# A change to a kernel

A Trainium2 kernel in Tile. Each change is traced through the code before it is run; then its result is given, and at the end why.

## The inputs

From the reference program:

~~~python
D_MODEL = 1024
BATCH = 1
SEQ = 512
DEPTH = 2
CHUNK = 64
RMS_EPS = 1e-6
DN_WIDTH = D_MODEL // 2
DN_DHEAD = 128
DN_HEADS = DN_WIDTH // DN_DHEAD
DN_CONV = 4
SA_WIDTH = D_MODEL // 4
SA_DHEAD = 64
SA_HEADS = SA_WIDTH // SA_DHEAD
SA_DKV = SA_DHEAD
IDX_HEADS = 4
IDX_DHEAD = 64
IDX_TOPK_MAX = 256
Q_BLOCK = 128
HG_WIDTH = D_MODEL // 4
HG_DHEAD = 64
HG_HEADS = HG_WIDTH // HG_DHEAD
D_MIX = DN_WIDTH + SA_WIDTH + HG_WIDTH
D_FF = 2816
FFN_CONV = 3
SPLIT_SIZES = (DN_WIDTH, DN_WIDTH, DN_WIDTH, DN_WIDTH, DN_HEADS, DN_HEADS,
               SA_WIDTH, SA_DKV, SA_DKV, IDX_HEADS * IDX_DHEAD, IDX_DHEAD, IDX_HEADS,
               HG_WIDTH, HG_WIDTH, HG_WIDTH, HG_WIDTH)
D_IN = sum(SPLIT_SIZES)
SPLIT_POINTS = tuple(int(p) for p in np.cumsum(SPLIT_SIZES)[:-1])
HEAD_DIM = 64
LRU_WIDTH = D_MODEL // 2
LRU_BLOCKS = LRU_WIDTH // HEAD_DIM
SB_HEADS = D_MODEL // 256
FOX_HEADS = D_MODEL // 256
SB_WIDTH = SB_HEADS * HEAD_DIM
CONV_WIDTH = 4
LRU_C = 8.0
def setup_inputs(seed=0):
    out = dict(first_inputs(seed))
    for name, value in second_inputs(seed + 1).items():
        if name != "x":
            out[name + "_2"] = value
    return out
def setup_inputs(seed=0):
    import zlib
    import numpy as np
    out = dict(_drawn_inputs(seed))
    spreads = {}
    factors = {'hg_lb': 7.337,
     'hg_norm': 2.996,
     'b_fgate_2': 34.216,
     'conv_b_2': 2.889,
     'b_rgate_2': 57.214,
     'b_igate_2': 32.888,
     'g_qk_2': 3.513}
    for name, (base, spread) in spreads.items():
        noise = np.random.default_rng([zlib.crc32(name.encode()), seed]).standard_normal(out[name].shape)
        drawn = base * np.exp(spread * noise) if base else spread * noise
        out[name] = __import__('jax').numpy.asarray(drawn.astype(out[name].dtype))
    for name, factor in factors.items():
        out[name] = (out[name] * factor).astype(out[name].dtype)
    return out
~~~

## The kernel

This version passes the check below. Parts that the changes do not touch are left out, as marked.

~~~python
from contextlib import ExitStack, contextmanager
import numpy as np
import concourse.bass as bass
import concourse.tile as tile
from concourse import mybir
F32 = mybir.dt.float32
F32R = mybir.dt.float32r
I32 = mybir.dt.int32
AF = mybir.ActivationFunctionType
ALU = mybir.AluOpType
AX = mybir.AxisListType
PSUM = bass.MemoryType.PSUM
MUL, ADD, SUB, MAX, MIN = ALU.mult, ALU.add, ALU.subtract, ALU.max, ALU.min
D, S, FF = 1024, 512, 2816
KD = D // 128
# ... lines 16 to 19 left out
ALL = slice(0, 512)
HALVES = (slice(0, 256), slice(256, 512))
# ... lines 22 to 40 left out
TOKC2 = 516
def constants():
# ... lines 43 to 48 left out
    for b in (1, 2, 4, 8, 16, 32):
        c1.append(one((ph // (2 * b) == f64 // (2 * b)) & (ph % (2 * b) < b) & (f64 % (2 * b) >= b)))
    c1.append(np.where((p < 64) & (f >= 64), NEG, 0.0).astype(np.float32))
# ... lines 52 to 54 left out
    c2.append(np.concatenate([one(np.broadcast_to(p == h, (128, 128))) for h in range(4)], 1))
# ... lines 56 to 63 left out
UNC, FBC = 2.09, 1.0
# ... lines 65 to 74 left out
ATB = ("dn", "dn", "cx")
HFF = ([(f"g{d}", 1) for d in range(8)], [(f"g{d}", 1, 1) for d in range(8, 12)])
CLK = {"A": 10.94, "B": 55.01, "C": 60.87, "G": 117.0, "D": 49.46}
def build(tc, a, out, layers=(0, 1), blocks=(1, 2), parts=None, dbg=None):
# ... lines 79 to 101 left out
    psum = ent(tc.tile_pool(name="psum", bufs=1, space=PSUM, reuse_waits="tile"))
    drp = ent(tc.tile_pool(name="drp", bufs=1, space=bass.MemoryType.DRAM))
    def tt(o, x, y, op):
        return V.tensor_tensor(o, x, y, op=op)
    def ts(o, x, s1, op0, s2=None, op1=None):
        if op1 is None:
            return V.tensor_scalar(o, x, s1, None, op0=op0)
        return V.tensor_scalar(o, x, s1, s2, op0=op0, op1=op1)
    def stt(o, x, s, y, op0, op1):
        return V.scalar_tensor_tensor(o, x, s, y, op0=op0, op1=op1)
    def act(o, x, f, **kw):
        return A.activation(o, x, f, **kw)
    def mm(o, l, r, start=True, stop=True, **kw):
        return PE.matmul(o, l, r, start=start, stop=stop, **kw)
    def bc(x, n):
        return x.unsqueeze(len(x.shape)).to_broadcast([*x.shape, n])
    def dump(name, ap):
        if dbg is not None and name in dbg:
            nc.sync.dma_start(dbg[name], ap)
    state = {"x": "dram"}
    @contextmanager
    def phase(name, **banks):
        with tc.tile_pool(name=name, bufs=2, reuse_waits="tile") as R:
            free = list(range(8))
            state["banks"] = {t: [free.pop(0) for _ in range(n)] for t, n in banks.items()}
            state["turn"] = [4, 5, 6, 7, 0, 1, 2, 3]
            yield R
    def bank(b, name):
        return psum.tile([128, 512], F32, tag=f"b{b}", name=name)
    def pst(tag="cx", name="ps"):
        turn = state["banks"][tag]
        turn.append(turn.pop(0))
        return bank(turn[-1], name)
    def pbig():
        state["turn"].append(state["turn"].pop(0))
        return bank(state["turn"][-1], "psl")
    def weave(*chains):
        q = [[t, i, g] for i, (t, g) in enumerate(chains)]
        while q:
            e = min(q)
            try:
                e[0] += next(e[2])
            except StopIteration:
                q.remove(e)
    ident = pers.tile([128, 128], F32, name="ident")
    ones = pers.tile([128, 1], F32, name="ones")
    V.memset(ones, 1.0)
    eps = pers.tile([128, 1], F32, name="eps")
    V.memset(eps, EPS)
    col = {}
    for b, n in ((1, N1C), (2, N2C)):
        for l in layers:
            t = pers.tile([128, n], F32, name=f"col{b}{l}")
            if b == 1 and l == layers[0]:
                with tc.high_priority(offset=2 * WPRI):
                    nc.sync.dma_start(t, a[f"cols{b}"][l])
            else:
                nc.sync.dma_start(t, a[f"cols{b}"][l])
            col[b, l] = t
    def c1(l, n, i=0, w=1):
        return col[1, l][:, C1[n] + i:C1[n] + i + w]
    def c2(l, n, i=0, w=1):
        return col[2, l][:, C2[n] + i:C2[n] + i + w]
    def split_w(src, shape_n, tiles=None, ahead=WPRI):
        with tc.high_priority(offset=WPRI):
            st = wp.tile([128, WBLK * 128], F32, name="wst", bufs=3)
            nc.sync.dma_start(st[:, :shape_n].rearrange("p (k c) -> p k c", k=src.shape[1]), src)
        with tc.high_priority(offset=ahead):
            hi, lo = tiles or [wp.tile([128, WBLK * 128], F32R, name=n, bufs=2) for n in ("whi", "wlo")]
            act(hi[:, :shape_n], st[:, :shape_n], AF.Copy)
            eng = G if state.get("mixer") else V
            eng.tensor_tensor(lo[:, :shape_n], st[:, :shape_n], hi[:, :shape_n].bitcast(F32), op=SUB)
        return hi, lo
    def lin(ps, blocks_, xs, order=None):
        n = sum(kt for _, kt, _ in blocks_)
        i = 0
        for k0, kt, src in blocks_:
            hi, lo = src if isinstance(src, tuple) else split_w(src, kt * 128)
            for q in order or range(kt):
                xh, xl = xs[k0 + q]
                w1, w2 = hi[:, q * 128:(q + 1) * 128], lo[:, q * 128:(q + 1) * 128]
                mm(ps, w1, xh, start=i == 0, stop=False)
                mm(ps, w1, xl, start=False, stop=False)
# ... lines 185 to 193 stand in the diff
            for j in range(4):
                t = slice(j * 128, (j + 1) * 128)
                for q in range(kt):
                    k = k0 + q
                    xh, xl = xs[k]
                    w1, w2 = hi[:, q * n:(q + 1) * n], lo[:, q * n:(q + 1) * n]
                    o = pss[j][:, :n]
# ... lines 201 to 206 stand in the diff
        return H[d][:, 0], H[d][:, 1]
    def split(hl, x, cols=slice(None)):
        act(hl[0][:, cols], x, AF.Copy)
        tt(hl[1][:, cols], x, hl[0][:, cols].bitcast(F32), SUB)
    class Sum:
        def __init__(self, pool, tags):
            self.pool, self.tags, self.acc, self.seen = pool, tags, None, set()
        def slot(self, c=ALL):
            (tag, bufs), (tag2, bufs2) = self.tags
            if self.acc is None:
                self.acc = self.pool.tile([128, 512], F32, tag=tag, name="sum", bufs=bufs)
            new = {0, 256} if c == ALL else {c.start}
            self.first = not self.seen & new
            self.seen |= new
            if self.first:
                return self.acc[:, c]
            self.q = self.pool.tile([128, 512], F32, tag=tag2, name="sq", bufs=bufs2)
            return self.q[:, c]
        def put(self, c=ALL, eng=V):
            if not self.first:
                eng.tensor_tensor(self.acc[:, c], self.acc[:, c], self.q[:, c], op=ADD)
        def cols(self, ps, col, c=ALL):
            n = (c.stop - c.start) // 128
            for j in range(n):
                mm(ps[:, col + j:col + j + 1], self.acc[:, c.start + j * 128:c.start + (j + 1) * 128], ones,
                   start=col + j == 0, stop=False, skip_group_check=True)
            return ps[:, col:col + n]
    def rstd(v):
        n = v.shape[1]
        r = sm.tile([128, 4], F32, name="nr")
        act(r[:, :n], v, AF.Sqrt, scale=1.0 / D, bias=eps)
        r2 = sm.tile([128, 4], F32, name="nr2")
        V.reciprocal(r2[:, :n], r[:, :n])
        return r2[:, :n]
    def row_of(r, t, c=ALL):
        pr = pst(name="psr")
        n = r.shape[1]
        for j in range(n):
            PE.transpose(pr[:, j * 128:(j + 1) * 128], r[:, j:j + 1].to_broadcast([128, 128]), ident)
        V.tensor_copy(t[:, c], pr[:, :n * 128])
        return t
    def new_row(name):
        return rowp.tile([128, 512], F32, name=name)
    def rsqrt(v, n):
        t = sm.tile([128, 32], I32, name="rqi")
        y = sm.tile([128, 32], F32, name="rqy")
        w = sm.tile([128, 32], F32, name="rqw")
        t, y, w = t[:, :n], y[:, :n], w[:, :n]
        ts(t, v.bitcast(I32), 1, ALU.logical_shift_right)
        ts(y.bitcast(I32), t, -1.0, MUL, float(0x5F3759DF), ADD)
        for _ in range(3):
            stt(w, v, -0.5, y, MUL, MUL)
            tt(w, w, y, MUL)
            stt(y, w, 1.5, y, ADD, MUL)
        return y
    def blocks_up(w, nt):
        return [(0, KD, w[nt])]
    def blocks_down(w, nt):
        return [(k0, kt, w[nt][:, k0:k0 + kt]) for k0, kt in ((0, 8), (8, 7), (15, 7))]
    def make_h(nxt, d, x, row, pool, tags, c=ALL):
        hl = new_h(d)
        hi, lo, x, row = hl[0][:, c], hl[1][:, c], x[:, c], row[:, c]
        if nxt[0] == "f1":
            g = c1(nxt[1], "gf_pre", d)
            act(hi, x, AF.Copy, scale=g)
            stt(lo, x, g, hi.bitcast(F32), MUL, SUB)
            return
        tags.append(tags.pop(0))
        t = pool.tile([128, 512], F32, tag=tags[-1][0], name="ht", bufs=tags[-1][1])[:, c]
        if nxt[0] == "m1":
            stt(t, x, c1(nxt[1], "g_pre", d), row, MUL, MUL)
            split((hi, lo), t)
        else:
            l, j = nxt[1:]
            stt(t, x, mod(l, j, 1, d), row, MUL, MUL)
            act(hi, t, AF.Identity, bias=mod(l, j, 0, d))
            stt(lo, t, mod(l, j, 0, d), hi.bitcast(F32), ADD, SUB)
    def warm(x=ones):
        dummy = sm.tile([128, 1], F32, name="dummy")
        act(dummy, x[:, :1], AF.Sqrt)
    def leave1(pool, l, full, tail, mgs, xs, tags, hts, nxt):
        yy, zz, xz = (Sum(pool, t) for t in tags)
        def take(d, ps, c):
# ... lines 290 to 292 left out
            stt(xz.slot(c), ps, g, xs[d][:, c], MUL, MUL)
# ... lines 294 to 305 left out
        def rows(i):
            c, ss = HALVES[i], new[:, 2 * i:2 * i + 2]
# ... lines 308 to 319 left out
        def update(i):
            c = HALVES[i]
            for d in range(KD):
                G.tensor_tensor(mgs[d][:, c], mgs[d][:, c], rbrow[:, c], op=MUL)
                tt(xs[d][:, c], xs[d][:, c], mgs[d][:, c], ADD)
                if nxt is None:
                    nc.sync.dma_start(out[:, d, c], xs[d][:, c])
                else:
                    make_h(nxt, d, xs[d], row, pool, hts[0], c)
                yield 1.0
        overlap(range(KD - nt, KD), part, take, rows, update, nxt, heads(pool, hts[1]))
        return xs, [new_h(d) for d in range(KD)], row
    class Mixed:
# ... lines 333 to 335 left out
        def products(self, i):
            c = HALVES[i]
# ... lines 338 to 343 left out
        def finish(self, xs, nxt, hws):
# ... lines 345 to 348 left out
            def update(i):
                c = HALVES[i]
                row_of(rstd(self.yy.cols(pst(name="psn"), 0, c)), rbrow, c)
                yield 2.0
                for d in range(KD):
                    (V if d % 2 else G).tensor_tensor(mgs[i][d], mgs[i][d], rbrow[:, c], op=MUL)
                    tt(xs[d][:, c], xs[d][:, c], mgs[i][d], ADD)
                    if nxt is None:
                        nc.sync.dma_start(out[:, d, c], xs[d][:, c])
                    else:
                        make_h(nxt, d, xs[d], row, pool, (), c)
                    yield 1.0
            def squares(i):
                c = HALVES[i]
                xx = Sum(pool, self.tags[1 + i])
                for d in range(KD):
                    act(xx.slot(c), xs[d][:, c], AF.Square)
# ... lines 366 to 375 left out
            state["head"] = head.pss
            return xs, [new_h(d) for d in range(KD)], row
    def turn_from(n):
        state["turn"] = [(n + i) % 8 for i in range(8)]
    def overlap(ds, part, take, rows, update, nxt, hws, early=False, lag=ROWC, half=0):
        head = Head(nxt, hws) if early else None
        def tail(i):
            for d in ds:
                ps = yield from part(d, HALVES[i])
                take(d, ps, HALVES[i])
        if not half:
            weave((0.0, tail(0)))
        weave((0.0, tail(1)), *([(RLAG, rows(0))] if not half else []))
# ... lines 389 to 393 left out
        state["head"] = head.pss
    def heads(pool, tags):
        tiles = [None] * (4 - sum(n for _, _, n in tags) // 2)
# ... lines 397 to 399 left out
    class Head:
        def __init__(self, nxt, tiles):
            self.srcs = self.pss = None
# ... lines 403 to 413 left out
            self.pss = [bank(b, "psl") for b in range(4)]
# ... lines 415 to 417 left out
        def some(self, i, t=0):
            c = HALVES[i]
            for k in range(KD if self.pss else 0):
                xh, xl = (x[:, c] for x in new_h(k))
                w = slice(k * 128, (k + 1) * 128)
                for n in (t, t + 1):
                    ps, (hi, lo) = self.pss[n], self.parts[n]
# ... lines 425 to 428 left out
    class Leave2:
        def __init__(self, pool, l, j, xs, tags, hts, nxt):
            self.pool, self.l, self.j, self.xs, self.hts, self.nxt = pool, l, j, xs, hts, nxt
            self.xx, self.row = Sum(pool, tags), new_row("row")
        def take(self, d, ps, c):
            x = self.xs[d][:, c]
# ... lines 435 to 440 left out
        def rows(self, i):
            c = HALVES[i]
# ... lines 443 to 446 left out
        def update(self, i):
            for d in range(KD if self.nxt else 0):
                make_h(self.nxt, d, self.xs[d], self.row, self.pool, self.hts[0], HALVES[i])
                yield 1.0
        def end(self, ds, part, early=False, half=0):
            overlap(ds, part, self.take, self.rows, self.update, self.nxt, heads(self.pool, self.hts[1]), early, half=half)
            return self.xs, [new_h(d) for d in range(KD)], self.row
    def twice(w):
        held = {}
        def blocks(d, c):
            if c == HALVES[0] or d < KD - 2:
# ... lines 458 to 460 left out
    def halves(blocks_of, xs, last, order=None):
        held, pss = {}, {}
        def part(d, c):
            if d not in held:
                held[d] = [(k0, kt, split_w(src, kt * 128, t)) for (k0, kt, src), t in zip(blocks_of(d), last[len(held)])]
                pss[d] = pbig()
            ps = pss[d][:, c]
            seq = [(w, k0, q) for k0, kt, w in held[d] for q in order or range(kt)]
            for i, ((hi, lo), k0, q) in enumerate(seq):
                xh, xl = (x[:, c] for x in xs[k0 + q])
# ... lines 471 to 477 left out
    def ffn1(l, xs, hs, rb, nxt):
        with phase(f"f1_{l}", mm=6, cx=2) as R:
# ... lines 480 to 482 left out
            for j in range(NF):
# ... lines 484 to 486 left out
                for nt, ps in up_pair(wu, j, hs):
# ... lines 488 to 493 left out
                    y.append(c)
# ... lines 495 to 498 left out
                gs.append((g[:, 0], g[:, 1]))
# ... lines 500 to 505 left out
            tags = [((f"acc{i}", 1), ("sqx", 1) if i == 2 else ("sq", 2)) for i in range(3)]
            return leave1(R, l, down, (2, halves(lambda d: blocks_down(wd, d), gs, held3())), mgs, xs,
# ... lines 508 to 513 left out
    def up_pair(w, j, hs):
        for i, nt in enumerate((j, NF + j)):
            yield nt, lin(pbig(), blocks_up(w, nt), hs) if j > 1 else state["head"][2 * j + i]
    def mix1(l, xs, hs, rb, nxt):
        with phase(f"m1_{l}", **M1B) as R:
            return mix1_in(l, xs, hs, nxt, R)
    def mix1_in(l, xs, hs, nxt, R):
# ... lines 521 to 524 left out
        kc = {}
        for n, w in (("upto", 128), ("after", 128), ("cbias", 128), ("id", 64), ("l0", 64), ("l1", 64), ("l2", 64),
                     ("l3", 64), ("l4", 64), ("l5", 64), ("first", 128)):
            kc[n] = KC[:, o:o + w]
# ... lines 529 to 531 left out
        if state["x"] == "sbuf":
            xd = drp.tile([128, KD, 512], F32, name=f"xd{l}")
            for d in range(KD):
                nc.sync.dma_start(xd[:, d], xs[d])
# ... lines 536 to 538 left out
        def proj(nt):
            return lin(pst("mm", "psl"), blocks_up(wt, nt), hs)
        N1 = R.tile([128, 4, TOKC], F32, name="n1", bufs=1)
        def tokens():
            pss = [pst(t, "pst") for t in ("mm", "mm", "cx", "dn")]
            lin_tok(pss, a["w1n"][l], 0, TOKC, TOKC, hs)
            for j in range(4):
                act(N1[:, j], pss[j][:, :TOKC], AF.Copy)
# ... lines 547 to 562 left out
        def dsa_scores():
            wis = R.tile([128, 4, 4], F32, name="wis", bufs=1)
            ts(wis, N1[:, :, 328:332], 0.0625, MUL)
            for blk in TOPO:
                n = 128 * (blk + 1)
                w = R.tile([128, n], F32, name=f"sc{blk}", bufs=1)
                for t in range(2):
                    pss = pair(sa["qi"][t], blk, sa["ki"], n, "cx")
                    for h, ps in zip((2 * t, 2 * t + 1), pss):
# ... lines 572 to 581 left out
            sa["b", 0] = kc["first"]
        def dsa_top():
            for blk in TOPO:
                w = sa["w", blk]
                for _ in range(16):
# ... lines 587 to 592 left out
        def dsa_q():
            sa["q"] = []
            for t in range(2):
                q = R.tile([128, 512], F32, tag=f"qi{t}", name=f"bq{t}", bufs=1)
                act(q, proj(BQ0 + t), AF.Copy, scale=0.125)
                sa["q"].append(q)
                yield 5.2
        def dsa_attend(t, blk):
# ... lines 601 to 603 left out
            pss = pair(sa["q"][t], blk, sa["k"], n, ATB[0])
            pp = [softmax(R, ps, n, sa["b", blk][:, :n], X[:, hh] if t else ("dt", 2)) for hh, ps in enumerate(pss)]
# ... lines 606 to 613 left out
        def dn_gates():
# ... lines 615 to 635 left out
            ls = (kc["upto"], kc["after"], ones.to_broadcast([128, 128]))
# ... lines 637 to 658 left out
        def dn_head(h):
# ... lines 660 to 667 left out
            for i in range(2):
                pn = pst("dn")
                for j in range(4):
                    PE.transpose(pn[:, blk(j)], kq[:, 1 - i, blk(j)], ident)
                    sq = R.tile([128, 128], F32, name="osq", bufs=2)
                    act(sq, pn[:, blk(j)], AF.Square, accum_out=v8[:, 4 * i + j:4 * i + j + 1])
# ... lines 674 to 690 left out
            tt(dS, dS, kc["cbias"].unsqueeze(1).to_broadcast([128, 4, 128]), ADD)
# ... lines 692 to 714 left out
            pq = pst("dn")
            for j in range(4):
                mm(pq[:, blk(j)], kq[:, 0, blk(j)], kq[:, 1, blk(j)])
            tt(MQ[p][:, hh], pq.rearrange("p (j c) -> p j c", c=128), dS, MUL)
# ... lines 719 to 727 left out
        def dn_inverse(p):
# ... lines 729 to 735 left out
            tt(U, MT, rep8(kc["l0"]), MUL)
            stt(U, U, -1.0, rep8(kc["id"]), MUL, ADD)
            V.transpose(flat(T), flat(U))
            for lv in range(1, 6):
                tt(N, MT, rep8(kc[f"l{lv}"]), MUL)
# ... lines 741 to 770 left out
        def dn_scan(p):
            st = None
            hs = (2 * p, 2 * p + 1)
            for j in range(4):
# ... lines 775 to 781 left out
                r = [dn["vb", h][:, j] for h in hs]
                if j:
                    for i, o in ((0, pu), (1, po)):
                        for hh, h in enumerate(hs):
                            mm(o[hh], KQ[h][:, i, blk(j)], st[:, hh])
                    rt = R.tile([128, 2, 128], F32, tag="dr", name="dr", bufs=1)
                    for hh, h in enumerate(hs):
                        stt(rt[:, hh], pu[hh], CC[h][:, 1, j:j + 1], r[hh], MUL, ADD)
                        r[hh] = rt[:, hh]
                    for hh, h in enumerate(hs):
# ... lines 792 to 795 left out
                if j < 3:
                    for hh, h in enumerate(hs):
# ... lines 798 to 800 left out
                if j < 3:
                    s2 = R.tile([128, 2, 128], F32, name=f"dS{p}", bufs=2)
                    for hh, h in enumerate(hs):
# ... lines 804 to 808 left out
                for hh, h in enumerate(hs):
# ... lines 810 to 816 left out
                for hh in range(2):
                    sq = R.tile([128, 128], F32, name="osq", bufs=2)
                    c = 8 * (j // 2) + 4 * (j % 2) + 2 * p + hh
                    act(sq, O[:, hh], AF.Square, accum_out=dn["v"][:, c:c + 1])
        def head_rms(src, O, n, w, eps_=EPS):
            sq = R.tile([128, 512], F32, name="dsq", bufs=2)
            sqv = sq[:, :n * w].rearrange("p (h d) -> p h d", d=w)
            act(sqv, src, AF.Square)
# ... lines 825 to 827 left out
            tt(O, src, bc(rsqrt(v[:, :n], n), w), MUL)
# ... lines 829 to 888 left out
        def hg_intra(t):
# ... lines 890 to 893 left out
            for lv in range(6, -1, -1):
                if lv < 6:
# ... lines 896 to 905 left out
                    L, Rr, mask = d, d, kc[f"l{lv}"]
                else:
                    L, Rr, mask = k, q, kc["id"]
# ... lines 909 to 950 left out
        def hg_out(t, gs):
# ... lines 952 to 962 left out
            for hh in range(2):
                kf = slice(64 * hh, 64 * hh + 64)
                pq = pst()
                for n in range(1, 8):
                    j, par = divmod(n, 2)
                    mm(pq[64 * par:64 * par + 64, j * 64:j * 64 + 64], e[kf, n * 64:n * 64 + 64], Ss[kf, n])
                pv = pq[:, :256].rearrange("p (j v) -> p j v", v=64)
# ... lines 970 to 1047 left out
        def sparse(t):
# ... lines 1049 to 1053 left out
            for blk in range(4):
# ... lines 1055 to 1057 left out
                if blk % 2:
                    while not dn["z"]:
                        yield 1.0
                    c = HALVES[blk // 2]
# ... lines 1062 to 1065 left out
        tokens()
# ... lines 1067 to 1070 left out
        for c in HALVES:
# ... lines 1072 to 1077 left out
    def pair(q, blk, ks, n, tag):
        pss = [pst(tag) for _ in range(2)]
        other = reader.get(pss[1].tensor.tag)
        for hh, ps in enumerate(pss):
# ... lines 1082 to 1086 left out
        return pss
    def softmax(R, ps, n, bias, to=("dt", 2)):
# ... lines 1089 to 1120 left out
        V.scalar_tensor_tensor(st, st, 1.0, row, op0=MUL, op1=MUL, accum_out=mods[l, "raw"][:, n:n + 1])
    ended = set()
    def ada_end(l, j):
        ended.add((l, j))
        m = mods[l, "raw"]
        r = slice(24 * j, 24 * j + 24)
        tt(m[:, r], m[:, r], c2(l, "bada", 24 * j, 24), ADD)
        sc, gt = m[:, 24 * j + 8:24 * j + 16], m[:, 24 * j + 16:24 * j + 24]
        stt(sc, sc, 1.0, c2(l, "gnorm", 8 * j, 8), ADD, MUL)
        f = 1.0 if j == 1 else 0.5
        ts(gt, gt, f, MUL, f, ADD)
    def ada_todo():
        for l in layers:
            for n in range(72):
                yield l, n
    todo = ada_todo()
    def ada_some(n, row, upto):
        for _ in range(n):
            l_n = peek.pop() if peek else next(todo, None)
            if l_n is None:
                return
            if l_n[0] > upto:
                peek.append(l_n)
                return
            ada_step(*l_n, row)
            if l_n[1] % 24 == 23:
                ada_end(l_n[0], l_n[1] // 24)
    peek = []
    def mod(l, j, t, d):
        assert (l, j) in ended
        n = 24 * j + 8 * t + d
        return mods[l, "raw"][:, n:n + 1]
    def ffn2(l, j, xs, hs, rb, nxt):
        i = j // 2
        with phase(f"f2_{l}{j}", mm=6, cx=2) as R:
            wu, wd = a["w_up2"][l, i], a["w_dn2"][l, i]
            gs = []
            row = ada_row(R) if (l, j) != (1, 2) else None
            for n in range(NF):
                if row is not None and n > 1:
                    ada_some(1, row, 1)
                (_, pg), (_, pu) = up_pair(wu, n, hs)
                y = R.tile([128, 512], F32, name="fy")
                act(y, pg, AF.Silu)
                tt(y, y, pu, MUL)
                g = R.tile([128, 2, 512], F32R, name=f"g{n}", bufs=1)
                split((g[:, 0], g[:, 1]), y)
                gs.append((g[:, 0], g[:, 1]))
            turn_from(6)
            end = Leave2(R, l, j, xs, (("acc", 1), ("sq", 2)), ([("fy", 2), ("fy", 2), ("ht", 2), ("ht", 2)], HFF[1]), nxt)
            for d in range(KD - 2):
                end.take(d, lin(pbig(), blocks_down(wd, d), gs), ALL)
                if row is not None:
                    ada_some(ADD2, row, 1)
            if nxt is not None:
                warm(end.xx.acc)
            return end.end((KD - 2, KD - 1), halves(lambda d: blocks_down(wd, d), gs, held3(R)))
    def mix2(l, j, xs, hs, rb, nxt):
        with phase(f"m2_{l}", mm=2, po=2, cx=2, tp=2) as R:
            return mix2_in(l, xs, hs, nxt, R)
    def mix2_in(l, xs, hs, nxt, R):
        KC = R.tile([128, _K2.shape[1]], F32, name="k2c", bufs=1)
        with tc.high_priority(offset=WPRI):
            nc.sync.dma_start(KC, a["k2"])
        o = 0
        kc = {}
        for n, w in (("causal", 128), ("past", 128), ("ones0", 512), ("half", 2), ("sel", 512)):
            kc[n] = KC[:, o:o + w]
            o += w
        WG = {}
        for n in ("wr", "wi"):
            t = R.tile([128, 4, 128], F32, name=f"g{n}", bufs=1)
            V.memset(t, 0.0)
            src = a[n][l].rearrange("(t e) i j -> e i t j", e=2)
            for e in range(2):
                nc.sync.dma_start(t[64 * e:64 * e + 64, :, 64 * e:64 * e + 64], src[e])
            WG[n] = t
        wt = a["w2t"][l]
        state["mixer"] = True
# ... lines 1200 to 1209 stand in the diff
        done = set()
        def attend(pp, nb, po, v0, q0, to=("pT", 2)):
            pts = [transpose_blocks(R, p, nb, "tp", to) for p in pp]
            for kb in range(nb):
                for hh, pt in ((1, pts[1]), (0, pts[0])):
                    mm(po[64 * hh:64 * hh + 64, q0], N2[:, kb, v0 + 64 * hh:v0 + 64 * hh + 64],
                       pt[:, kb * 128:kb * 128 + 128], start=kb == 0, stop=kb == nb - 1, skip_group_check=True)
# ... lines 1217 to 1222 stand in the diff
            for i in range(4):
                ps = state["head"][i]
# ... lines 1225 to 1234 stand in the diff
            r = rsqrt(v, 32)
            for i in range(4):
                e = R.tile([128, 8, 64], F32, name="fe", bufs=2)
                V.tensor_copy(e, bc(r[:, 8 * i:8 * i + 8], 64))
                pr = pst()
                for j in range(4):
                    PE.transpose(pr[:, j * 128:j * 128 + 128],
                                 e[:, 2 * j:2 * j + 2].rearrange("p h d -> p (h d)"), ident)
                tt(raw[:, i], raw[:, i], pr, MUL)
                yield 1.0
            fx["q"], fx["k"] = (raw[:, 0], raw[:, 1]), (raw[:, 2], raw[:, 3])
        def fox_gates():
            z = R.tile([128, 4, 4], F32, name="fz", bufs=1)
            b = c2(l, "bfg", 0, 4).unsqueeze(1).to_broadcast([128, 4, 4])
            tt(z, N2[:, :, 512:516], b, ADD)
            e = R.tile([128, 20], F32, name="fe1", bufs=1)
            act(e[:, :16], z.rearrange("p a b -> p (a b)"), AF.Abs)
            act(e[:, 16:], c2(l, "lam", 0, 4), AF.Abs)
            act(e, e, AF.Exp, scale=-1.0)
            act(e, e, AF.Ln, bias=1.0)
            stt(z, z, 0.0, e[:, :16].rearrange("p (a b) -> p a b", b=4), MIN, SUB)
            lru_small(e[:, 16:])
            pf = pst()
            for j in range(4):
                PE.transpose(pf[:4, j * 128:j * 128 + 128], z[:, j], ident)
            one = R.tile([4, 512], F32, name="f1", bufs=1)
            V.memset(one, 1.0)
            FT = R.tile([4, 512], F32, name="fT", bufs=1)
            V.tensor_tensor_scan(FT, one, pf[:4], 0.0, op0=MUL, op1=ADD)
            pn = pst()
            for j in range(4):
                PE.transpose(pn[:, 4 * j:4 * j + 4], FT[:, j * 128:j * 128 + 128], ident[:4, :4])
            FN = R.tile([128, 16], F32, name="fN", bufs=1)
            V.tensor_copy(FN, pn[:, :16])
            fx["FT"], fx["FN"] = FT, FN
        def fox_row(h):
            pf = pst(name="pf")
            mm(pf, kc["sel"][:4, h * 128:h * 128 + 128], fx["FT"])
            row = R.tile([128, 512], F32, name=f"frow{h}", bufs=1)
            V.tensor_copy(row, pf)
            return row
        def fox_attend(t):
            heads_ = (2 * t, 2 * t + 1)
            rows_ = [fox_row(h) for h in heads_]
            po = pst("po", "pso")
            for blk in range(4):
                n = 128 * (blk + 1)
                q0 = slice(blk * 128, blk * 128 + 128)
                fbs = []
                for h, row in zip(heads_, rows_):
                    fb = R.tile([128, 512], F32, tag=("fb", "sbe")[t], name="fb", bufs=2)
                    act(fb[:, :n], row[:, :n], AF.Identity, scale=-1.0,
                        bias=fx["FN"][:, 4 * blk + h:4 * blk + h + 1])
                    tt(fb[:, n - 128:n], fb[:, n - 128:n], kc["causal"], ADD)
                    fbs.append(fb)
                pss = pair(fx["q"][t], blk, [fx["k"][t]] * 2, n, "cx")
                pp = [softmax(R, ps, n, fb[:, :n], (("dt", "sbE")[t], 2)) for ps, fb in zip(pss, fbs)]
                attend(pp, blk + 1, po, 256 + t * 128, q0, (("pT", "sbs")[t], 2))
                yield 4.0 + 1.6 * blk
            act(fx["q"][t], po, AF.Copy)
            ys[6 + t] = fx["q"][t]
            done.add(6 + t)
        sb = {}
        def sb_in():
            for i in range(4):
                t = R.tile([128, 512], F32, name=f"sb{i}", bufs=1)
                act(t, proj(8 + i), AF.Copy, scale=0.125 if i < 2 else 1.0)
                sb[i] = t
                yield 5.2
        def sb_attend(t, i):
            if i == 0:
                sb["po", t] = pst("po", "pso")
            po = sb["po", t]
            for blk in (2 * i, 2 * i + 1):
                n = 128 * (blk + 1)
                q0 = slice(blk * 128, blk * 128 + 128)
                EE = []
                for hh, ps in enumerate(pair(sb[t], blk, [sb[2 + t]] * 2, n, "cx")):
                    be = R.tile([128, 512], F32, tag=("sbe", "fb")[t], name="sbe", bufs=2)
                    s = R.tile([128, 512], F32, tag=("sbs", "dt")[t], name="sbs", bufs=2)
                    with tc.issue_after(lru["gelu" if i else "sqrt"].ins):
                        act(be[:, :n], ps[:, :n], AF.Sigmoid)
                        sb["last"] = act(s[:, :n], ps[:, :n], AF.Sigmoid, scale=-1.0)
                    tag, bufs = (("sbE", 2), (f"frow{1 + hh}", 1))[t]
                    E = R.tile([128, 512], F32, tag=tag, name="sbE", bufs=bufs)
                    V.memset(E[:, n - 1:n], 1.0)
                    V.tensor_tensor_scan(E[:, 0:n - 1][:, ::-1], s[:, 1:n][:, ::-1],
                                         kc["ones0"][:, 513 - n:512][:, ::-1], 1.0, op0=MUL, op1=MAX)
                    tt(E[:, :n], E[:, :n], be[:, :n], MUL)
                    tt(E[:, n - 128:n], E[:, n - 128:n], kc["past"], MUL)
                    EE.append(E)
                attend(EE, blk + 1, po, t * 128, q0)
                yield 4.0 + 1.8 * blk
            c = HALVES[i]
            act(sb[t][:, c], po[:, c], AF.Copy)
            ys[4 + t] = sb[t]
            done.add((4 + t, i))
        lru = {}
        sp = R.tile([128, 4, 4], F32, name="sp", bufs=1)
        hb = R.tile([128, 8], F32, name="hb", bufs=1)
        ts(hb, col[2, l][:, C2["br"]:C2["br"] + 8], 0.5, MUL)
        def lru_small(e):
            ts(sp[:, 1], c2(l, "lam", 0, 4), -1.0, MUL, 0.0, MAX)
            tt(sp[:, 0], e, sp[:, 1], ADD)
            ts(sp[:, 1], sp[:, 0], -4.0, MUL)
        def lru_in(t):
            ps = proj(t)
            u = R.tile([128, 512], F32, tag="ht", name="lu", bufs=2)
            w = lambda i: c2(l, "convw", 4 * t + i)
            act(u, ps, AF.Identity, scale=w(3), bias=c2(l, "convb", t))
            for i in range(3):
                s_ = 3 - i
                stt(u[:, s_:], ps[:, :512 - s_], w(i), u[:, s_:], MUL, ADD)
            if t == 0:
                for n in ("r", "i", "a"):
                    lru[n] = R.tile([128, 4, 512], F32, name="l" + n, bufs=1)
            pr = pst("tp")
            mm(pr, WG["wr"][:, t], u)
            pi = pst("tp")
            mm(pi, WG["wi"][:, t], u)
            r, i_ = lru["r"][:, t], lru["i"][:, t]
            act(r, pr, AF.Tanh, scale=0.5, bias=hb[:, t:t + 1])
            act(i_, pi, AF.Tanh, scale=0.5, bias=hb[:, 4 + t:5 + t])
            stt(i_, i_, 1.0, u, ADD, MUL)
        def lru_decay():
            r = lru["r"]
            with tc.issue_after(state["exp"].ins):
                act(lru["a"], r, AF.Exp)
                act(r, r, AF.Tanh, scale=-0.5)
                lru["sqrt"] = act(r, r, AF.Sqrt)
        def lru_gate():
            g = R.tile([128, 4, 512], F32, name="lg", bufs=1)
            lru["g"] = g
            for t in range(3):
                act(g[:, t], proj(4 + t), AF.Copy)
                yield 5.2
            last = proj(7)
            yield 5.2
            yield from wait((4, 0), (5, 0))
            with tc.issue_after(sb["last"].ins):
                lru["gelu"] = act(g[:, :3], g[:, :3], AF.Gelu_apprx_tanh)
            with tc.issue_after(lru["gelu"].ins):
                lru["gelu"] = act(g[:, 3], last, AF.Gelu_apprx_tanh)
        def lru_scan(t):
            r, i_, A_ = (lru[n][:, t] for n in ("r", "i", "a"))
# ... lines 1380 to 1390 stand in the diff
            sq = [R.tile([128, 512], F32, tag=t, name="nsq", bufs=b)[:, c] for t, b in (("nacc", 1), ("nsq", 2))]
            acc = None
            for n, k in enumerate(grp):
                if n > 1:
                    sq[1] = R.tile([128, 512], F32, tag="nsq", name="nsq", bufs=2)[:, c]
                act(sq[n > 0], ys[k][:, c], AF.Square)
                if 0 < n < len(grp) - 1:
                    tt(sq[0], sq[0], sq[1], ADD)
            ps = pst(name="psn")
            w = (c.stop - c.start) // 128
            for n, q in enumerate(sq):
                for j in range(w):
                    mm(ps[:, j:j + 1], q[:, j * 128:j * 128 + 128], ones, start=n + j == 0, stop=n > 0 and j == w - 1)
            r = sm.tile([128, 4], F32, name="nr")[:, :w]
            ts(r, ps[:, :w], 1.0 / (128 * len(grp)), MUL, EPS, ADD)
            rows[tag] = row_of(rsqrt(r, w), rows.get(tag) or R.tile([128, 512], F32, name=tag, bufs=1), c)
        rows = {}
        def close(grp, tag, c=ALL):
            for k in grp:
                y = ys[k][:, c]
                stt(y, y, c2(l, "gmix", k), rows[tag][:, c], MUL, MUL)
                split(om[k], y, c)
        def wait(*names):
            while not set(names) <= done:
                yield 0.5
        def fox(t):
            if t == 0:
                yield from fox_in()
                fox_gates()
                yield 3.0
                done.add("fox")
            yield from wait("fox")
            yield FXC * t
            yield from fox_attend(t)
        def fill():
            for t in range(4):
                lru_in(t)
                yield 6.5
            yield from wait("fox")
            for t in range(4):
                r = lru["r"][:, t]
                ts(r, r, 1.0, ADD, sp[:, 1, t:t + 1], MUL)
            done.add("lru")
            yield from sb_in()
            tokens(0)
            done.add("sb")
            yield 10.0
            yield from lru_gate()
            done.add("gate")
        def unit():
            yield from wait("lru", 6, 7)
            lru_decay()
            done.add("decay")
            stats((6, 7), "r6")
            yield 2.0
            for t in range(4):
# ... lines 1447 to 1463 stand in the diff
            yield from sb_attend(t, 0)
            yield from wait("gelu")
            yield SBC * t
            yield from sb_attend(t, 1)
        wo = twice(a["w_out2"][l])
        order = (6, 7, 4, 5, 0, 1, 2, 3)
        end = Leave2(R, l, 1, xs, (("frow0", 1), ("fe", 2)),
                     ([("sbe", 2), ("sbs", 2), ("fb", 2)], [(t, 1, 2) for t in ("la", "lg", "li", "lr")]), nxt)
        def part(d, c):
            ps = lin((pbig() if "out" in done else pst("mm", "psl"))[:, c], wo(d, c),
                     [(hi[:, c], lo[:, c]) for hi, lo in om], order)
            yield 2.6
            return ps
        def first_half():
            yield from wait("half")
            state["mixer"] = False
            for d in range(KD):
                ps = yield from part(d, HALVES[0])
                end.take(d, ps, HALVES[0])
            yield from end.rows(0)
        def second_half():
            yield from wait((4, 1), (5, 1))
            stats((4, 5), "r4", HALVES[1])
            close((4, 5), "r4", HALVES[1])
        weave(*((0.1 * h, f(h)) for f in (fox, stick) for h in range(2)), (FIL, fill()), (0.9, unit()), (1.0, first_half()),
              (0.0, second_half()))
        done.add("out")
        warm()
        turn_from(0)
        return end.end(range(KD)[::-1], part, True, 1)
    def start(nxt):
        with phase("start", mm=2, cx=6) as R:
            xs = [X[:, d] for d in range(KD)]
            def load(c, ahead):
                with tc.high_priority(offset=ahead):
                    for d in (slice(0, 4), slice(4, 8)):
                        nc.sync.dma_start(X[:, d, c], a["xT"][:, d, c])
            load(HALVES[0], 2 * WPRI)
            with tc.high_priority(offset=2 * WPRI):
                nc.sync.dma_start(ident, a["ident"])
            row = new_row("row")
            new = state["xx"] = sm.tile([128, 4], F32, name="xx")
            warm()
            if nxt[0][1] == "2":
                ada_some(144, ada_row(R), 1)
            def rows(i):
                c = HALVES[i]
                if i:
                    load(c, WPRI)
                xx = Sum(R, ((f"acc{i}", 1), ("sq", 3)))
                for d in range(KD):
                    act(xx.slot(c), xs[d][:, c], AF.Square)
                    xx.put(c, G if i else V)
                ss = new[:, 2 * i:2 * i + 2]
                V.tensor_copy(ss, xx.cols(pst(name="psn"), 0, c))
                row_of(rstd(ss), row, c)
                state["mixer"] = True
                yield 1.0
            def update(i):
                for d in range(KD):
                    make_h(nxt, d, xs[d], row, R, [("ht", 4)], HALVES[i])
                    yield 1.0
            overlap((), None, None, rows, update, nxt, heads(R, [(f"hw{i}", 1, 2) for i in range(4)]), lag=STC)
            state["mixer"] = False
            return xs, [new_h(d) for d in range(KD)], row
    st = start(parts[0])
    for p, nxt in zip(parts, list(parts[1:]) + [None]):
        st = {"m1": mix1, "f1": ffn1, "f2": ffn2, "m2": mix2}[p[0]](*p[1:], *st, nxt)
    es.close()
def pack(i):
    c = np.ascontiguousarray
    def tiles(w):
        k, n = w.shape
        return w.reshape(k // 128, 128, n // 128, 128).transpose(2, 1, 0, 3)
    def toks(w):
        k, n = w.shape
        return w.reshape(k // 128, 128, n).transpose(1, 0, 2)
    def vec(v):
        return v.reshape(-1, 128).T
# ... lines 1543 to 1553 left out
    for l in range(2):
# ... lines 1555 to 1558 left out
        t1.append(tiles(np.concatenate(cols, 1)))
        n1.append(toks(np.concatenate([g(l, "ci", 0, 256), g(l, "bv", 0, 64), g(l, "ab", 0, 4), g(l, "aa", 0, 4),
# ... lines 1561 to 1566 left out
    for l in range(2):
# ... lines 1568 to 1570 left out
        cs.append(np.concatenate([vec(i["g_mix_pre"][l]), vec(i["g_mix_post"][l]), vec(i["g_ffn_pre"][l]),
# ... lines 1572 to 1576 left out
    for l in range(2):
        t2.append(tiles(np.concatenate([w[l][:, 0:1024], w[l][:, 1024:1536], w[l][:, 1792:2304]], 1)))
        n2.append(toks(np.concatenate([w[l][:, 1536:1792], w[l][:, 2304:2564]], 1)))
# ... lines 1580 to 1582 left out
        cs.append(np.concatenate([vec(i["b_ada_2"][l]), gn, cw, vec(i["conv_b_2"][l]), vec(i["b_rgate_2"][l]),
                                  vec(i["b_igate_2"][l]), vec(i["lru_lambda_2"][l]), dup(gq[0]), dup(gq[1]),
                                  vec(i["g_mix_out_2"][l]), rep(i["b_fgate_2"][l])], 1))
    r["w2t"], r["w2n"], r["cols2"] = np.stack(t2), np.stack(n2), np.stack(cs)
# ... lines 1587 to 1610 left out
~~~

## The check

Each version is built for the chip and then run in the instruction-level simulator with its race detector on. The run must end, and the outputs must be finite and agree with the reference within bounds. A version can fail by a data race, a semaphore race, a deadlock, NaN or inf, wrong values, a read of memory that it has not written, or a refusal by the build. The simulator fills memory that was never written with NaN and refuses most reads of bytes that still belong to an earlier tile. Tile gives a tile its slot at its first write; tiles of one tag take their slots in the order in which the code first writes them, while other ready work may be reordered; a deadlock over slots is found when the kernel is built.

## Change 1, to the kernel above

~~~diff
--- before.py
+++ after.py
@@ -185,9 +185,10 @@
                 mm(ps, w2, xh, start=False, stop=i == n - 1)
                 i += 1
         return ps
-    def lin_tok(pss, src, c0, c1_, width, xs):
+    def lin_tok(pss, src, c0, c1_, width, xs, between=()):
         n = c1_ - c0
         kb = (WBLK * 128) // n
+        between = list(between)
         for k0 in range(0, KD, kb):
             kt = min(kb, KD - k0)
             hi, lo = split_w(src[:, k0:k0 + kt, c0:c1_], kt * n)
@@ -201,6 +202,8 @@
                     mm(o, xh[:, t], w1, start=k == 0, stop=False)
                     mm(o, xl[:, t], w1, start=False, stop=False)
                     mm(o, xh[:, t], w2, start=False, stop=k == KD - 1)
+                if between:
+                    between.pop(0)()
     H = [hp.tile([128, 2, 512], F32R, name=f"h{d}") for d in range(KD)]
     X = xp.tile([128, KD, 512], F32, name="x")
     def new_h(d):
@@ -1200,10 +1203,10 @@
         def proj(nt):
             return lin(pst("mm", "psl"), blocks_up(wt, nt), hs)
         N2 = R.tile([128, 4, TOKC2], F32, name="n2", bufs=1)
-        def tokens(i):
+        def tokens(i, between=()):
             c0, c1_ = (0, 256, TOKC2)[i:i + 2]
             pss = [pst(t, "pst") for t in (TK1 if i else TK0)]
-            lin_tok(pss, a["w2n"][l], c0, c1_, TOKC2, hs)
+            lin_tok(pss, a["w2n"][l], c0, c1_, TOKC2, hs, between)
             for j in range(4):
                 act(N2[:, j, c0:c1_], pss[j][:, :c1_ - c0], AF.Copy)
         ys = [None] * 8
@@ -1217,6 +1220,7 @@
         fx = {}
         def fox_in():
             pq = pst()
+            sqs = []
             raw = R.tile([128, 4, 512], F32, name="fraw", bufs=1)
             gq = R.tile([128, 1], F32, name="gq", bufs=1)
             ts(gq, c2(l, "gqk", 0), 0.125, MUL)
@@ -1225,10 +1229,12 @@
                 tag, bufs = (("nsq", 2), ("nsq", 2), ("nacc", 1), ("pT", 2))[i]
                 sq = R.tile([128, 512], F32, tag=tag, name="nsq", bufs=bufs)
                 act(sq, ps, AF.Square)
-                for j in range(4):
-                    mm(pq[:, 8 * i + 2 * j:8 * i + 2 * j + 2], sq[:, j * 128:j * 128 + 128], kc["half"])
+                sqs.append(sq)
                 act(raw[:, i], ps, AF.Copy, scale=gq if i < 2 else c2(l, "gqk", 1))
-            tokens(1)
+            def sums(i, j):
+                o = 8 * i + 2 * j
+                return lambda: mm(pq[:, o:o + 2], sqs[i][:, j * 128:j * 128 + 128], kc["half"])
+            tokens(1, [sums(i, j) for i in range(4) for j in range(4)])
             yield 6.0
             v = sm.tile([128, 32], F32, name="v32")
             ts(v, pq[:, :32], 1.0 / 64, MUL, EPS, ADD)
@@ -1380,11 +1386,11 @@
             stt(r, A_, 1.0, r, ADD, MUL)
             stt(i_, r, 0.5, i_, MUL, MUL)
             V.tensor_tensor_scan(r, A_, i_, 0.0, op0=MUL, op1=ADD)
-        def lru_out():
+        def lru_out(c):
             g = lru["g"]
             for t in range(4):
                 r = lru["r"][:, t]
-                tt(r, r, g[:, t], MUL)
+                tt(r[:, c], r[:, c], g[:, t, c], MUL)
                 ys[t] = r
         om = [new_h(k) for k in range(KD)]
         def stats(grp, tag, c=ALL):
@@ -1447,17 +1453,20 @@
                 lru_scan(t)
                 yield 2.0
             yield from wait("gate")
-            lru_out()
+            close((6, 7), "r6")
+            lru_out(HALVES[0])
             done.add("gelu")
-            close((6, 7), "r6")
             yield UNC
             stats((4, 5), "r4", HALVES[0])
+            stats((0, 1, 2, 3), "r0", HALVES[0])
             close((4, 5), "r4", HALVES[0])
-            yield UNC
-            stats((0, 1, 2, 3), "r0")
-            close((0, 1, 2, 3), "r0")
+            close((0, 1, 2, 3), "r0", HALVES[0])
             yield UNC
             done.add("half")
+            lru_out(HALVES[1])
+            stats((0, 1, 2, 3), "r0", HALVES[1])
+            close((0, 1, 2, 3), "r0", HALVES[1])
+            yield UNC
         def stick(t):
             yield from wait("sb", "decay")
             yield SBC * t
~~~

### Trace

1. The hunks, in order.
- `lin_tok` gains `between=()` and copies it with `between = list(between)`; no buffer is touched.
- The end of `lin_tok`'s loop gains `if between: between.pop(0)()`, which issues one extra PE instruction per pass of whichever loop encloses it.
- `tokens(i, between=())` passes the list on; its `pss` banks and `N2` are unchanged.
- `fox_in` gains `sqs = []`.
- `fox_in` no longer issues its `mm(pq...)` in place. It collects four `sq` tiles (tags nsq, nsq, nacc, pT) and gives sixteen closures to `tokens(1, ...)`. The target is `pq[:, 0:32]`, a bank of tag cx.
- `lru_out(c)` works on a column half of `lru["r"]` and `lru["g"]`.
- `unit` reorders `close`, `lru_out` and `stats`, and splits the r0 group into halves.

2. Where does the pop stand? In `lin_tok` the loop `for k0 in range(0, KD, kb):` is indented 8, `for j in range(4):` 12, and `for q in range(kt):` 16, with the `mm` lines at 20. The new `if between:` is at 16, so it is in the body of `j`, after the `q` loop. One closure is issued per pair (k0, j), and the hunk shows `H = [...]` straight after it, so nothing in `lin_tok` flushes a remainder.

3. How many pairs are there? `tokens(1)` takes `(0, 256, TOKC2)[1:3]` = (256, 516), so n = 260, and `kb = (WBLK * 128) // 260`. The line that sets WBLK is left out, but it has a lower bound. `blocks_up` gives `(0, KD, w[nt])`, so `lin` calls `split_w(src, 8 * 128)`, which writes `st[:, :1024]` of a `[128, WBLK * 128]` tile and rearranges it with k = 8. That tile must hold 1024 columns, so WBLK is at least 8.
- WBLK = 8: kb = 1024 // 260 = 3, k0 = 0, 3, 6 with kt = 3, 3, 2. Three trips by four j give 12 pops.
- WBLK = 9: kb = 1152 // 260 = 4, two trips, 8 pops.
- A larger WBLK never gives more trips. Sixteen pops need four trips, hence kb = 2 and WBLK * 128 below 780, which contradicts 1024.

4. How many closures are there? `[sums(i, j) for i in range(4) for j in range(4)]` has 16, i outermost. By hand for WBLK = 8:
- k0 = 0, j = 0: pop sums(0,0), columns 0:2. At j = 3: sums(0,3), columns 6:8.
- k0 = 3, j = 0..3: sums(1,0) to sums(1,3), columns 8:16.
- k0 = 6, j = 0..3: sums(2,0) to sums(2,3), columns 16:24.

The loop ends with sums(3,0) to sums(3,3) still in `between`, which is a local copy and is dropped. Columns 24:32 of `pq` get no matmul. `tokens` has only the four `act(N2...)` after `lin_tok`, and `fox_in` goes on to `yield 6.0`.

5. Is the missing part read? After the yield, `ts(v, pq[:, :32], 1.0 / 64, MUL, EPS, ADD)` reads all 32 columns. Could another instruction write 24:32 under that tile? `pq = pst()` is a fresh tile, and the only writer shown for it was the removed loop, now the closures. A `start` matmul does not fill the rest: the Trainium skill's PSUM page says `first_mm` clears the written bits of the bank and not the data, so the unnamed columns keep old bytes. Those bytes are either never written or belong to the earlier tile of that bank. `r = rsqrt(v, 32)` and `r[:, 24:32]` then scale `raw[:, 3]`, the second k tile, so the read is not idle. The suspicion follows through to a failure on every schedule: a read of bytes this tile never wrote.

6. Does the closure bind its indices rightly? `sums(i, j)` is a function that makes its own `o`, and the lambda holds that call's i and j. No late binding occurs. `sqs[0..3]` are all appended before the call. `kc["half"]` is a 2-column operand and `sq` a 128-column one, as in the removed line. This closes.

7. Do the `sq` tiles live long enough? Tags nsq twice with 2 slots, nacc 1, pT 2: the four tiles have separate slots, and no other tile of those tags is written in code order inside `tokens(1)`. This closes.

8. Could the interleaving on PE lock over banks? `pss` come from TK1, whose value is left out. `pq` takes cx bank 4 from an initial turn of (4, 5) if no cx tile preceded it. Were TK1 to name cx twice, a `pss` tile could share that bank and its first write would wait for the release of `pq`, while PE still owes later sums into `pq`. The printed lines do not settle TK1, so this remains only possible. Sums interleaving with `pss` accumulations in different banks are harmless, since the zero region is per bank and quadrant.

9. The halved r0 group: `lru_out(HALVES[0])` writes `r[:, c]` for 0:256 and sets `ys[0..3]`; `stats` and `close` on that half read only those columns. `done.add("half")` follows `close` for r0 half 0, r4 half 0 and full r6, all of which `first_half` reads. The second `lru_out` writes 256:512 before its `stats`. `rows.get("r0")` returns the same tile for the second half, whose 256:512 columns are written by `row_of` before `close` reads them. This closes.

10. Who needs the second half? `part` over `HALVES[1]` runs in `end.end(..., True, 1)`, after `weave` has drained `unit`, so `om[0..3]` half 1 has been written in code order. `heads` reuses tags la, lg, li, lr only after that, behind the last reads of `g` and `r`. `close((6, 7), "r6")` ahead of `lru_out` reads rows and ys that `stats((6, 7), "r6")` and fox already provided. `g[:, t, c]` is a legal slice of `[128, 4, 512]`. This closes.

11. Weighing. The split of the r0 group looks sound. The bank question is open and rests on an unseen constant. The dropped closures are certain for any WBLK the kernel's own `split_w` calls allow: at most 12 of 16 sums are issued, and `ts(v, pq[:, :32], ...)` reads at least columns 24:32 unwritten. The forecast is that the simulator stops at that read, as memory that holds another tile's data or none, before wrong k norms could reach an output.

Verdict before the run: it reads memory that it has not written, or goes out of bounds (chance of passing: 3 in 100).

### Result

The version read memory that it had not written, or went out of bounds.

~~~text
RuntimeError: Attempt to read data for psum tensor ps_17444 (id: 617) accessed memory that's potentially conflicting with
  - psl_16825 (line 130, 
~~~

## Trying a fix

Steps 3 to 5 found this. In the message `ps_17444` (id 617) fits `pq`, named by the default of `pst`; `psl_16825`, with line 130, is the bank's earlier tile, and the text is cut there. A repair must issue the closures that `lin_tok` leaves over.

~~~diff
--- before.py
+++ after.py
@@ -205,4 +205,6 @@
                 if between:
                     between.pop(0)()
+        for f in between:
+            f()
     H = [hp.tile([128, 2, 512], F32R, name=f"h{d}") for d in range(KD)]
     X = xp.tile([128, KD, 512], F32, name="x")
~~~

The loop after the last `k0` trip issues every remaining sum, so all of columns 0:32 of `pq` are written before `ts` reads them, whatever `WBLK` is. Other callers pass nothing and stay unchanged. The added matmuls only read the held `sq` tiles and need no new slot. The main risk is a bank lock with `TK1`, which the failing build did not show, or a fault in the halved r0 group that the early stop hid. Chance of passing: 88 in 100.

The patched version passed the check.

The run confirms that the flush lets the check pass, in the simulator and not on a chip. It cures the fault: all sixteen sums are issued. It gives up interleaving for the leftovers, at least four, which now follow the last `pss` matmuls in the code. "The added matmuls only read the held `sq` tiles" is false, since they also write `pq[:, o:o + 2]`. No run tested the halved r0 group alone.

## Why change 1 failed

The rule that decides the case is stated in the check above: the simulator refuses most reads of bytes that still belong to an earlier tile. Before the change, `fox_in` issued all sixteen `mm(pq[...], ...)` in its own loops, so no count in `lin_tok` mattered. A chip would be harmed (not run): the Trainium skill's PSUM page says `first_mm` clears bits and not data, so stale values would scale `raw[:, 3]`.

The trace in hindsight. The forecast was right, and for the right cause. Steps 3 to 5 decided it, and they hold.

Step 3 worked around the unprinted `WBLK` with a bound from `split_w`, which holds. Step 8 left open a lock-up over banks because TK1 is not printed. The patched version still interleaves at least four of the sums (twelve if `WBLK` is 8, whose line is left out) with the `pss` matmuls, one per pass of `j`, keeps the bank choice, and was built and run, so that doubt is settled for the check. The halved r0 group of steps 9 and 10 also stands in the patched version.

To carry over. When a block of work is turned into a list that another loop drains, count the loop's pops against the list's length, and look for a flush of the remainder before the first read of the result.
